# Neighborhood-attention encoder layer with expert-choice mixture of experts, two inputs

A Trainium2 kernel in raw Bass, and a series of changes to it. Each change is traced through the code, then its result is given.

The kernel runs two trunks of 512 tokens through RMS norm, windowed attention in four groups of four heads, an output projection added to `xh`, and a router. Both trunks then share 16 experts, whose gathered rows pass through gate, up and down products and are scatter-added into `h_dram`, after which a final norm writes `y`. Weight pairs stream through four slots: the sync queue loads `raw`, the scalar engine copies a high part, the vector engine subtracts to get the rest, and the tensor engine forms three products. Each engine has its own hand-ordered instruction stream, and counting semaphores such as `high_done`, `rest_done`, `pair_used`, `h_done` and `ys_done` order them. PSUM banks are reused between stages, with banks 4 and 5 serving the V projection, the attention values, the output products, the logits and the `down` accumulation.

## The inputs

The reference program's inputs, by name, type and shape:

~~~text
x_prompt: float32 [1, 512, 1024]
x_sample: float32 [1, 512, 1024]
norm_mix_g: float32 [1, 1024]
norm_ffn_g: float32 [1, 1024]
final_norm_g: float32 [1024]
na_w_qkv: float32 [1, 1024, 3072]
na_rpb: float32 [1, 16, 15, 31]
na_w_o: float32 [1, 1024, 1024]
pool_w: float32 [0, 4, 256, 256]
pool_scale: float32 [0, 1024]
gla_w_in: float32 [0, 1024, 3104]
gla_w_gate_f: float32 [0, 16, 512]
gla_b_gate_f: float32 [0, 512]
gla_w_gate_b: float32 [0, 16, 512]
gla_b_gate_b: float32 [0, 512]
gla_norm_g: float32 [0, 1024]
gla_w_o: float32 [0, 1024, 1024]
router_w: float32 [1, 1024, 16]
moe_w_gate: float32 [1, 16, 1024, 2048]
moe_w_up: float32 [1, 16, 1024, 2048]
moe_w_down: float32 [1, 16, 2048, 1024]
~~~

## The kernel

This version passes the check below.

~~~python
import numpy as np
import concourse.bass as bass
from concourse import mybir
from contextlib import ExitStack
F32 = mybir.dt.float32
F32R = mybir.dt.float32r
U32 = mybir.dt.uint32
ALU = mybir.AluOpType
ACT = mybir.ActivationFunctionType
AX = mybir.AxisListType
P = 128
D = 1024
T = 512
TRUNKS = 2
GRID_W = 64
ROWS = T // GRID_W
KW = 16
KH = 8
HEADS = 16
HD = D // HEADS
E = 16
CAP = 2 * T // E
F = 2048
EPS = 1e-6
MASKED = -1e30
KC = D // P
TILES = T // P
QCOLS = GRID_W // TILES
WIN = 2 * P
WIN_COL = [min(max(QCOLS * i - KW // 2, 0), GRID_W - WIN // ROWS) for i in range(TILES)]
KIND = [0, 1, 1, 2]
GROUP = 4
GROUPS = HEADS // GROUP
GC = GROUP * HD
SLOTS = 4
PAIR = 2048
HALF = F // 2
BANK = 512
FRONT_Q = TRUNKS * GROUPS
GU_PAIRS = 8
D_PAIRS = 4
HT_AFTER = 6
def encoder_kernel(nc, x, g_mix, g_ffn, g_fin, w_qkv, bias, w_o, router_w, w_gate, w_up, w_down, identity, y):
    h_dram = nc.dram_tensor("h_rows", [TRUNKS * T, D], F32).ap()
    u_dram = nc.dram_tensor("u_rows", [TRUNKS * T, D], F32).ap()
    wqkv_v = w_qkv.rearrange("(k p) n -> p k n", p=P)
    wo_v = w_o.rearrange("(k p) n -> p k n", p=P)
    with ExitStack() as ctx:
        def sb(name, shape, dt=F32):
            return ctx.enter_context(nc.sbuf_tensor(name, shape, dt))
        def sem(name):
            return ctx.enter_context(nc.semaphore(name))
        raw = sb("raw", [P, SLOTS, PAIR])
        w_high = sb("w_high", [P, SLOTS, PAIR], F32R)
        w_rest = sb("w_rest", [P, SLOTS, PAIR], F32R)
        xh = sb("xh", [P, TILES, D])
        arena = sb("arena", [P, TILES, D])
        ut_high = sb("ut_high", [P, KC * T], F32R)
        ut_rest = sb("ut_rest", [P, KC * T], F32R)
        qz = sb("qz", [P, 2, 2, T])
        kt = sb("kt", [P, 2, T])
        v = sb("v", [P, TILES, GC])
        v_off = sb("v_off", [P, TILES - 1, GC])
        bias_sb = sb("bias_sb", [P, 2, 3, WIN])
        o = sb("o", [P, TILES, GC])
        ot_high = sb("ot_high", [P, 2, T], F32R)
        ot_rest = sb("ot_rest", [P, 2, T], F32R)
        grow = sb("grow", [P, D])
        ident = sb("ident", [P, P])
        rw = sb("rw", [P, KC, E])
        aff = sb("aff", [P, TILES, TRUNKS * E])
        lg = sb("lg", [P, TILES, E])
        ssq = sb("ssq", [P, 24])
        var = sb("var", [P, 24])
        sdev = sb("sdev", [P, 24])
        rstd = sb("rstd", [P, 24])
        newt = sb("newt", [P, 3, 24])
        mx = sb("mx", [P, 2, TILES])
        nmx = sb("nmx", [P, 2, TILES])
        psum_row = sb("psum_row", [P, 2, TILES])
        rinv = sb("rinv", [P, 2, TILES])
        lstat = sb("lstat", [P, TRUNKS, 3, TILES])
        topv = sb("topv", [TRUNKS * E, CAP])
        topi = sb("topi", [TRUNKS * E, CAP], U32)
        topt = sb("topt", [TRUNKS * E, 3, CAP], U32)
        gv = sb("gv", [TRUNKS * E, 2, CAP])
        gi = sb("gi", [TRUNKS * E, 2, CAP])
        gate_w = sb("gate_w", [P, E])
        rows = sb("rows", [P, E], U32)
        scores = arena[:, 0:2, :].rearrange("p s (i k) -> p s i k", i=TILES)
        pt = arena[:, 2:4, :]
        affw = arena[0:TRUNKS * E, 0, 0:T]
        xg = xh[:, 0, :]
        silu = xh[:, 1, :]
        hid = xh[:, 2, :]
        ys = xh[:, 3, :]
        xt_high = ut_high[:, 0:D]
        xt_rest = ut_rest[:, 0:D]
        ht_high = ut_high[:, D:2 * D]
        ht_rest = ut_rest[:, D:2 * D]
        ps = ctx.enter_context(nc.psum_tensor("ps", [P, 8 * BANK], F32))
        def bank(b, n=1):
            return ps[:, b * BANK:(b + n) * BANK]
        const_in = sem("const_in")
        bias_in = [sem(f"bias_in{s}") for s in range(2)]
        x_in = sem("x_in")
        grow_in = sem("grow_in")
        raw_in = [sem(f"raw_in{j}") for j in range(SLOTS)]
        voff_in = sem("voff_in")
        h_out = sem("h_out")
        u_out = sem("u_out")
        gathered = sem("gathered")
        scattered = sem("scattered")
        h_in = [sem(f"h_in{c}") for c in range(TRUNKS)]
        y_out = sem("y_out")
        high_done = sem("high_done")
        rest_done = sem("rest_done")
        pair_used = sem("pair_used")
        zeros_done = sem("zeros_done")
        ssq_done = sem("ssq_done")
        var_done = sem("var_done")
        sdev_done = sem("sdev_done")
        norm_step = sem("norm_step")
        xs_done = sem("xs_done")
        xt_front = sem("xt_front")
        uth_done = sem("uth_done")
        utr_done = sem("utr_done")
        q_done, k_done, v_done = sem("q_done"), sem("k_done"), sem("v_done")
        s_mm = sem("s_mm")
        max_done = sem("max_done")
        nmx_done = sem("nmx_done")
        exp_done = sem("exp_done")
        pt_mm = sem("pt_mm")
        pt_act, pt_dve = sem("pt_act"), sem("pt_dve")
        pv_mm = sem("pv_mm")
        rinv_done = sem("rinv_done")
        o_done = sem("o_done")
        ot_mm = sem("ot_mm")
        oth_done, otr_done = sem("oth_done"), sem("otr_done")
        wo_mm = sem("wo_mm")
        h_done = sem("h_done")
        rt_mm = sem("rt_mm")
        rt_copied = sem("rt_copied")
        rt_used = sem("rt_used")
        lg_step = sem("lg_step")
        lexp_done = sem("lexp_done")
        aff_done = sem("aff_done")
        afft_mm = sem("afft_mm")
        top_step = sem("top_step")
        top_done = sem("top_done")
        route_mm = sem("route_mm")
        route_done = sem("route_done")
        xt_mm, xth_done, xtr_done = sem("xt_mm"), sem("xth_done"), sem("xtr_done")
        silu_done, hid_done = sem("silu_done"), sem("hid_done")
        ht_mm, hth_done, htr_done = sem("ht_mm"), sem("hth_done"), sem("htr_done")
        ys_done = sem("ys_done")
        fin_done = sem("fin_done")
        block = ctx.enter_context(nc.Block())
        def body_q(e, i):
            return FRONT_Q + GU_PAIRS // SLOTS + (2 * (GU_PAIRS + D_PAIRS) // SLOTS) * e + i // SLOTS
        @block.sync
        def _(sp):
            sp.dma_start(ident[:, :], identity).then_inc(const_in, 16)
            sp.dma_start(rw[:, :, :], router_w.rearrange("(k p) e -> p k e", p=P)).then_inc(const_in, 16)
            def load(q, j, src, first=False):
                if not first:
                    sp.wait_ge(rest_done, SLOTS * (q - 1) + j + 1)
                sp.dma_start(raw[:, j, :].rearrange("p (k n) -> p k n", k=src.shape[1]), src).then_inc(raw_in[j], 16)
            def load_group(G, g, j, first=False):
                if j < 3:
                    load(G, j, wqkv_v[:, :, bass.ds(j * D + g * GC, GC)], first)
                else:
                    load(G, j, wo_v[:, bass.ds(2 * g, 2), :], first)
            def load_bias(G, g, hh, first=False):
                if not first:
                    sp.wait_ge(max_done, TILES * (GROUP * G + hh - 1))
                sp.dma_start(bias_sb[:, hh % 2, :, :].rearrange("p a k -> p (a k)"),
                             bias[bass.ds((g * GROUP + hh) * P, P), :]).then_inc(bias_in[hh % 2], 16)
            def load_gate_up(e, h, q_of, lo=0, hi=GU_PAIRS):
                for jj in range(lo, hi):
                    src = (w_gate, w_up)[jj % 2]
                    rows_ = src[bass.ds(e * D + (jj // 2) * 2 * P, 2 * P), h * HALF:(h + 1) * HALF]
                    load(q_of(jj), jj % SLOTS, rows_.rearrange("(k p) n -> p k n", p=P))
            def load_down(e, h, q_of):
                for jj in range(D_PAIRS):
                    rows_ = w_down[bass.ds(e * F + h * HALF + jj * 2 * P, 2 * P), :]
                    load(q_of(jj), jj % SLOTS, rows_.rearrange("(k p) n -> p k n", p=P))
            def group(G, g, load_next, first=False):
                load_bias(G, g, 0, first)
                load_bias(G, g, 1, first)
                load_next()
                load_bias(G, g, 2)
                load_bias(G, g, 3)
            def next_pairs(G, g):
                return lambda: [load_group(G, g, j) for j in range(SLOTS)]
            for j in range(SLOTS):
                load_group(0, 0, j, first=True)
            group(0, 0, next_pairs(1, 1), first=True)
            with sp.Fori(1, GROUPS - 1) as g:
                group(g, g, next_pairs(g + 1, g + 1))
            group(GROUPS - 1, GROUPS - 1, next_pairs(GROUPS, 0))
            with sp.Fori(0, GROUPS - 1) as g:
                group(g + GROUPS, g, next_pairs(g + GROUPS + 1, g + 1))
            first_q = lambda i: FRONT_Q + i // SLOTS
            group(2 * GROUPS - 1, GROUPS - 1, lambda: load_gate_up(0, 0, first_q, 0, SLOTS))
            load_gate_up(0, 0, first_q, SLOTS, GU_PAIRS)
            with sp.Fori(0, E - 1) as e:
                at = lambda s: lambda i: body_q(e, s + i)
                load_gate_up(e, 1, at(0))
                load_down(e, 0, at(GU_PAIRS))
                load_gate_up(e + 1, 0, at(GU_PAIRS + D_PAIRS))
                load_down(e, 1, at(2 * GU_PAIRS + D_PAIRS))
            at = lambda s: lambda i: body_q(E - 1, s + i)
            load_gate_up(E - 1, 1, at(0))
            load_down(E - 1, 0, at(GU_PAIRS))
            load_down(E - 1, 1, at(GU_PAIRS + D_PAIRS))
            sp.wait_ge(scattered, 16 * E)
            sp.dma_start(xh[:, :, :], h_dram[0:T, :].rearrange("(i p) d -> p i d", p=P)).then_inc(h_in[0], 16)
            sp.dma_start(arena[:, :, :], h_dram[T:2 * T, :].rearrange("(i p) d -> p i d", p=P)).then_inc(h_in[1], 16)
            for c, buf in enumerate((xh, arena)):
                for i in range(TILES):
                    sp.wait_ge(fin_done, c * TILES + i + 1)
                    sp.dma_start(y[c * T + i * P:c * T + (i + 1) * P, :], buf[:, i, :]).then_inc(y_out, 16)
            sp.wait_ge(y_out, 16 * TRUNKS * TILES)
        @block.gpsimd
        def _(pool):
            def load_grow(g):
                pool.dma_start(grow[:, :], g.broadcast_to([P, D])).then_inc(grow_in, 16)
            nc.gpsimd.memset(qz[HD:P, 0, :, :], 0.0).then_inc(zeros_done, 1)
            nc.gpsimd.memset(qz[0:HD, 1, :, :], 0.0).then_inc(zeros_done, 1)
            for b in range(TRUNKS):
                if b:
                    pool.wait_ge(xs_done, TILES * 2 * b)
                    pool.wait_ge(h_out, 16 * b)
                pool.dma_start(xh[:, :, :], x[b * T:(b + 1) * T, :].rearrange("(i p) d -> p i d", p=P)).then_inc(x_in, 16)
                load_grow(g_mix)
                pool.wait_ge(xs_done, TILES * (2 * b + 1))
                load_grow(g_ffn)
                pool.wait_ge(h_done, GROUPS * TILES * (b + 1))
                pool.dma_start(h_dram[b * T:(b + 1) * T, :].rearrange("(i p) d -> p i d", p=P), xh[:, :, :]).then_inc(h_out, 16)
                pool.wait_ge(xs_done, TILES * 2 * (b + 1))
                pool.dma_start(u_dram[b * T:(b + 1) * T, :].rearrange("(i p) d -> p i d", p=P), arena[:, :, :]).then_inc(u_out, 16)
            load_grow(g_fin)
            def gather(e):
                pool.indirect_dma_start(xg, None, u_dram, bass.IndirectOffsetOnAxis(ap=rows[:, e:e + 1], axis=0)).then_inc(gathered, 16)
            pool.wait_ge(u_out, 16 * TRUNKS)
            pool.wait_ge(h_out, 16 * TRUNKS)
            pool.wait_ge(route_done, 1)
            gather(0)
            for e in range(E):
                if e + 1 < E:
                    pool.wait_ge(xt_mm, e + 1)
                    gather(e + 1)
                pool.wait_ge(ys_done, e + 1)
                if e:
                    pool.wait_ge(scattered, 16 * e)
                pool.indirect_dma_start(h_dram, bass.IndirectOffsetOnAxis(ap=rows[:, e:e + 1], axis=0), ys, None,
                                        compute_op=ALU.add).then_inc(scattered, 16)
            pool.wait_ge(scattered, 16 * E)
        @block.scalar
        def _(act):
            def high(q, j):
                act.wait_ge(raw_in[j], 16 * (q + 1))
                if not (isinstance(q, int) and q == 0):
                    act.wait_ge(pair_used, SLOTS * (q - 1) + j + 1)
                nc.scalar.copy(w_high[:, j, :], raw[:, j, :]).then_inc(high_done, 1)
            def squares(c, src, junk):
                for i in range(TILES):
                    nc.scalar.activation(junk(i), src[:, i, :], ACT.Square, accum_out=ssq[:, TILES * c + i:TILES * c + i + 1]).then_inc(ssq_done, 1)
                act.wait_ge(var_done, c + 1)
                nc.scalar.activation(sdev[:, TILES * c:TILES * (c + 1)], var[:, TILES * c:TILES * (c + 1)], ACT.Sqrt).then_inc(sdev_done, 1)
            def exponentials(A, s):
                act.wait_ge(nmx_done, A + 1)
                for i in range(TILES):
                    nc.scalar.activation(scores[:, s, i, :], scores[:, s, i, :], ACT.Exp, bias=nmx[:, s, i:i + 1],
                                         accum_out=psum_row[:, s, i:i + 1]).then_inc(exp_done, 1)
            def copy_pt(A, s):
                act.wait_ge(pt_mm, A + 1)
                nc.scalar.copy(pt[:, s, 512:1024], bank(3)).then_inc(pt_act, 1)
            def group(G):
                act.wait_ge(pair_used, SLOTS * G + 1)
                for m in range(2):
                    for half in range(2):
                        part = slice(HD * half, HD * (half + 1))
                        nc.scalar.mul(qz[part, half, m, :], bank(m)[part, :], HD ** -0.5).then_inc(q_done, 1)
                act.wait_ge(pair_used, SLOTS * G + 3)
                nc.scalar.copy(v[:, :, :].rearrange("p i n -> p (i n)"), bank(4, 2)).then_inc(v_done, 1)
                act.wait_ge(v_done, G + 1)
                act.dma_start(v_off[0:HD, :, :], v[HD:P, 0:TILES - 1, :]).then_inc(voff_in, 16)
                act.dma_start(v_off[HD:P, :, :], v[0:HD, 1:TILES, :]).then_inc(voff_in, 16)
                high(G, 3)
                exponentials(GROUP * G, 0)
                high(G + 1, 0)
                exponentials(GROUP * G + 1, 1)
                copy_pt(GROUP * G, 0)
                high(G + 1, 1)
                exponentials(GROUP * G + 2, 0)
                copy_pt(GROUP * G + 1, 1)
                high(G + 1, 2)
                exponentials(GROUP * G + 3, 1)
                copy_pt(GROUP * G + 2, 0)
                copy_pt(GROUP * G + 3, 1)
                for f in range(2):
                    act.wait_ge(ot_mm, 2 * G + f + 1)
                    nc.scalar.copy(ot_high[:, f, :], bank(f)).then_inc(oth_done, 1)
            for b in range(TRUNKS):
                act.wait_ge(x_in, 16 * (b + 1))
                if b:
                    act.wait_ge(u_out, 16 * b)
                squares(2 * b, xh, lambda i: arena[:, i, :])
                for kc in range(KC):
                    act.wait_ge(xt_front, KC * b + kc + 1)
                    nc.scalar.copy(ut_high[:, kc * T:(kc + 1) * T], bank(kc % 2)).then_inc(uth_done, 1)
                if b == 0:
                    for j in range(3):
                        high(0, j)
                with act.Fori(0, GROUPS) as g:
                    group(g + GROUPS * b)
                act.wait_ge(h_done, GROUPS * TILES * (b + 1))
                squares(2 * b + 1, xh, lambda i: arena[:, i, :])
                for kc in range(KC):
                    act.wait_ge(rt_mm, KC * b + kc + 1)
                    if kc >= 2:
                        act.wait_ge(rt_used, KC * b + kc - 1)
                    nc.scalar.copy(kt[:, kc % 2, :], bank(kc % 2)).then_inc(rt_copied, 1)
                act.wait_ge(lg_step, 2 * (b + 1))
                nc.scalar.activation(lg[:, :, :], lg[:, :, :], ACT.Exp).then_inc(lexp_done, 1)
            def step_silu(s, used_by_gate_up):
                act.wait_ge(pair_used, used_by_gate_up)
                nc.scalar.activation(silu, bank(0, 2), ACT.Silu).then_inc(silu_done, 1)
            def rows_high(e):
                act.wait_ge(xt_mm, e + 1)
                nc.scalar.copy(xt_high, bank(6, 2)).then_inc(xth_done, 1)
            def hidden_high(s):
                act.wait_ge(ht_mm, s + 1)
                nc.scalar.copy(ht_high, bank(6, 2)).then_inc(hth_done, 1)
            def result(e, used_by_down):
                act.wait_ge(pair_used, used_by_down)
                act.wait_ge(scattered, 16 * e)
                nc.scalar.activation(ys, bank(4, 2), ACT.Copy, scale=gate_w[:, bass.ds(e, 1)]).then_inc(ys_done, 1)
            def highs(q_of, lo, hi):
                for i in range(lo, hi):
                    high(q_of(i), i % SLOTS)
            first_q = lambda i: FRONT_Q + i // SLOTS
            high(first_q(3), 3)
            rows_high(0)
            highs(first_q, 4, GU_PAIRS)
            step_silu(0, SLOTS * FRONT_Q + GU_PAIRS)
            last = lambda e: (lambda i: body_q(e, i))
            highs(last(0), 0, HT_AFTER)
            hidden_high(0)
            with act.Fori(0, E - 1) as e:
                highs(last(e), HT_AFTER, 12)
                step_silu(2 * e + 1, SLOTS * body_q(e, 0) + 8)
                rows_high(e + 1)
                highs(last(e), 12, 12 + HT_AFTER)
                hidden_high(2 * e + 1)
                highs(last(e), 12 + HT_AFTER, 24)
                step_silu(2 * e + 2, SLOTS * body_q(e, 0) + 20)
                highs(last(e + 1), 0, HT_AFTER)
                hidden_high(2 * e + 2)
                result(e, SLOTS * body_q(e, 0) + 24)
            highs(last(E - 1), HT_AFTER, 12)
            step_silu(2 * E - 1, SLOTS * body_q(E - 1, 0) + 8)
            highs(last(E - 1), 12, 16)
            hidden_high(2 * E - 1)
            result(E - 1, SLOTS * body_q(E - 1, 0) + 16)
            for c, buf in enumerate((xh, arena)):
                act.wait_ge(h_in[c], 16)
                squares(4 + c, buf, lambda i: raw[:, 2 * c + i // 2, (i % 2) * D:(i % 2 + 1) * D])
        @block.vector
        def _(dve):
            def rest(q, j):
                dve.wait_ge(high_done, SLOTS * q + j + 1)
                nc.vector.tensor_tensor(w_rest[:, j, :], raw[:, j, :], w_high[:, j, :].bitcast(F32), ALU.subtract).then_inc(rest_done, 1)
            def one_over_rms(c):
                cols = slice(TILES * c, TILES * (c + 1))
                dve.wait_ge(ssq_done, TILES * (c + 1))
                nc.vector.tensor_scalar(var[:, cols], ssq[:, cols], 1.0 / D, EPS, ALU.mult, ALU.add).then_inc(var_done, 1)
                dve.wait_ge(sdev_done, c + 1)
                n = 5 * c
                nc.vector.reciprocal(newt[:, 0, cols], sdev[:, cols]).then_inc(norm_step, 1)
                dve.wait_ge(norm_step, n + 1)
                nc.vector.tensor_tensor(newt[:, 1, cols], newt[:, 0, cols], newt[:, 0, cols], ALU.mult).then_inc(norm_step, 1)
                dve.wait_ge(norm_step, n + 2)
                nc.vector.tensor_tensor(newt[:, 2, cols], newt[:, 1, cols], var[:, cols], ALU.mult).then_inc(norm_step, 1)
                dve.wait_ge(norm_step, n + 3)
                nc.vector.tensor_scalar(newt[:, 1, cols], newt[:, 2, cols], -0.5, 1.5, ALU.mult, ALU.add).then_inc(norm_step, 1)
                dve.wait_ge(norm_step, n + 4)
                nc.vector.tensor_tensor(rstd[:, cols], newt[:, 0, cols], newt[:, 1, cols], ALU.mult).then_inc(norm_step, 1)
                dve.wait_ge(norm_step, n + 5)
            def normalise(c, dst, src, i, done):
                nc.vector.scalar_tensor_tensor(out=dst[:, i, :], in0=src[:, i, :], scalar=rstd[:, TILES * c + i:TILES * c + i + 1],
                                               in1=grow[:, :], op0=ALU.mult, op1=ALU.mult).then_inc(done, 1)
            def biased(A, G, s, hh):
                dve.wait_ge(s_mm, A + 1)
                dve.wait_ge(bias_in[hh % 2], 16 * (2 * G + hh // 2 + 1))
                nc.vector.memset(nmx[:, s, :], 0.0)
                base = (6, 0)[s]
                for i in range(TILES):
                    nc.vector.tensor_tensor_reduce(out=scores[:, s, i, :], in0=ps[:, base * BANK + i * WIN:base * BANK + (i + 1) * WIN],
                                                   in1=bias_sb[:, hh % 2, KIND[i], :], scale=1.0, scalar=-3e38, op0=ALU.add,
                                                   op1=ALU.max, accum_out=mx[:, s, i:i + 1]).then_inc(max_done, 1)
                dve.wait_ge(max_done, TILES * (A + 1))
                nc.vector.tensor_scalar(nmx[:, s, :], mx[:, s, :], -1.0, None, ALU.mult).then_inc(nmx_done, 1)
            def copy_pt(A, s):
                dve.wait_ge(pt_mm, A + 1)
                nc.vector.tensor_copy(pt[:, s, 0:512], bank(2)).then_inc(pt_dve, 1)
            def output(A, s, hh):
                nc.vector.reciprocal(rinv[:, s, :], psum_row[:, s, :]).then_inc(rinv_done, 1)
                dve.wait_ge(rinv_done, A + 1)
                dve.wait_ge(pv_mm, A + 1)
                nc.vector.tensor_tensor(o[:, :, hh * HD:(hh + 1) * HD],
                                        bank(4 + s)[:, 0:TILES * HD].rearrange("p (i n) -> p i n", i=TILES),
                                        rinv[:, s, :].rearrange("p (i a) -> p i a", a=1).broadcast_to([P, TILES, HD]), ALU.mult).then_inc(o_done, 1)
            def group(G):
                A = GROUP * G
                dve.wait_ge(pair_used, SLOTS * G + 2)
                nc.vector.tensor_copy(kt[:, :, :].rearrange("p m t -> p (m t)"), bank(2, 2)).then_inc(k_done, 1)
                rest(G, 3)
                biased(A, G, 0, 0)
                rest(G + 1, 0)
                biased(A + 1, G, 1, 1)
                copy_pt(A, 0)
                output(A, 0, 0)
                rest(G + 1, 1)
                biased(A + 2, G, 0, 2)
                copy_pt(A + 1, 1)
                output(A + 1, 1, 1)
                rest(G + 1, 2)
                biased(A + 3, G, 1, 3)
                copy_pt(A + 2, 0)
                output(A + 2, 0, 2)
                copy_pt(A + 3, 1)
                output(A + 3, 1, 3)
                for f in range(2):
                    dve.wait_ge(oth_done, 2 * G + f + 1)
                    nc.vector.tensor_tensor(ot_rest[:, f, :], bank(f), ot_high[:, f, :].bitcast(F32), ALU.subtract).then_inc(otr_done, 1)
                for i in range(TILES):
                    if i + 1 < TILES:
                        dve.wait_ge(wo_mm, (TILES - 1) * G + i + 1)
                    else:
                        dve.wait_ge(pair_used, SLOTS * (G + 1))
                    nc.vector.tensor_tensor(xh[:, i, :], bank(4 + 2 * (i % 2), 2), xh[:, i, :], ALU.add).then_inc(h_done, 1)
            for b in range(TRUNKS):
                one_over_rms(2 * b)
                dve.wait_ge(grow_in, 16 * (2 * b + 1))
                for i in range(TILES):
                    normalise(2 * b, arena, xh, i, xs_done)
                for kc in range(KC):
                    dve.wait_ge(uth_done, KC * b + kc + 1)
                    nc.vector.tensor_tensor(ut_rest[:, kc * T:(kc + 1) * T], bank(kc % 2),
                                            ut_high[:, kc * T:(kc + 1) * T].bitcast(F32), ALU.subtract).then_inc(utr_done, 1)
                if b == 0:
                    for j in range(3):
                        rest(0, j)
                with dve.Fori(0, GROUPS) as g:
                    group(g + GROUPS * b)
                one_over_rms(2 * b + 1)
                dve.wait_ge(grow_in, 16 * (2 * b + 2))
                for i in range(TILES):
                    normalise(2 * b + 1, arena, xh, i, xs_done)
                dve.wait_ge(rt_used, KC * (b + 1))
                logits = bank(4, 4).rearrange("p (i n) -> p i n", i=TILES)[:, :, 0:E]
                spread = lambda a: a.rearrange("p (i a) -> p i a", a=1).broadcast_to([P, TILES, E])
                nc.vector.tensor_reduce(lstat[:, b, 0, :], logits, AX.X, ALU.max).then_inc(lg_step, 1)
                dve.wait_ge(lg_step, 2 * b + 1)
                nc.vector.tensor_tensor(lg[:, :, :], logits, spread(lstat[:, b, 0, :]), ALU.subtract).then_inc(lg_step, 1)
                dve.wait_ge(lexp_done, b + 1)
                nc.vector.tensor_reduce(lstat[:, b, 1, :], lg[:, :, :], AX.X, ALU.add).then_inc(aff_done, 1)
                dve.wait_ge(aff_done, 3 * b + 1)
                nc.vector.reciprocal(lstat[:, b, 2, :], lstat[:, b, 1, :]).then_inc(aff_done, 1)
                dve.wait_ge(aff_done, 3 * b + 2)
                nc.vector.tensor_tensor(aff[:, :, b * E:(b + 1) * E], lg[:, :, :], spread(lstat[:, b, 2, :]), ALU.mult).then_inc(aff_done, 1)
                if b == 0:
                    dve.wait_ge(u_out, 16)
                    dve.wait_ge(aff_done, 3)
            count = 0
            def link(instruction):
                nonlocal count
                count += 1
                instruction.then_inc(top_step, 1)
                dve.wait_ge(top_step, count)
            dve.wait_ge(u_out, 32)
            dve.wait_ge(afft_mm, 1)
            link(nc.vector.tensor_copy(affw.rearrange("e (r i c) -> e r i c", r=ROWS, i=TILES),
                                       bank(0)[0:TRUNKS * E, :].rearrange("e (i c r) -> e r i c", i=TILES, r=ROWS)))
            for k in range(CAP // 8):
                best = topv[:, 8 * k:8 * k + 8]
                link(nc.vector.max(best, affw))
                link(nc.vector.max_index(topi[:, 8 * k:8 * k + 8], best, affw))
                if k + 1 < CAP // 8:
                    link(nc.vector.match_replace(affw, best, affw, -1.0))
            link(nc.vector.tensor_scalar(topt[:, 0, :], topi[:, :], GRID_W - 1, ROWS.bit_length() - 1, ALU.bitwise_and, ALU.logical_shift_left))
            link(nc.vector.tensor_scalar(topt[:, 1, :], topi[:, :], GRID_W.bit_length() - 1, None, ALU.logical_shift_right))
            link(nc.vector.tensor_tensor(topt[:, 2, :], topt[:, 0, :], topt[:, 1, :], ALU.bitwise_or))
            for k in range(2):
                nc.vector.tensor_copy(gv[:, k, :], topv[:, :]).then_inc(top_done, 1)
                nc.vector.tensor_copy(gi[:, k, :], topt[:, 2, :]).then_inc(top_done, 1)
            dve.wait_ge(route_mm, 1)
            link(nc.vector.tensor_copy(gate_w[0:CAP, :], bank(1)[0:CAP, 0:E]))
            link(nc.vector.tensor_copy(gate_w[CAP:P, :], bank(1)[CAP:P, E:2 * E]))
            link(nc.vector.tensor_copy(rows[0:CAP, :], bank(1)[0:CAP, 2 * E:3 * E]))
            nc.vector.tensor_scalar(rows[CAP:P, :], bank(1)[CAP:P, 3 * E:4 * E], float(T), None, ALU.add).then_inc(route_done, 1)
            def step_hidden(s):
                dve.wait_ge(silu_done, s + 1)
                nc.vector.tensor_tensor(hid, bank(2, 2), silu, ALU.mult).then_inc(hid_done, 1)
            def rows_rest(e):
                dve.wait_ge(xth_done, e + 1)
                nc.vector.tensor_tensor(xt_rest, bank(6, 2), xt_high.bitcast(F32), ALU.subtract).then_inc(xtr_done, 1)
            def hidden_rest(s):
                dve.wait_ge(hth_done, s + 1)
                nc.vector.tensor_tensor(ht_rest, bank(6, 2), ht_high.bitcast(F32), ALU.subtract).then_inc(htr_done, 1)
            def rests(q_of, lo, hi):
                for i in range(lo, hi):
                    rest(q_of(i), i % SLOTS)
            first_q = lambda i: FRONT_Q + i // SLOTS
            rest(first_q(3), 3)
            rows_rest(0)
            rests(first_q, 4, GU_PAIRS)
            step_hidden(0)
            last = lambda e: (lambda i: body_q(e, i))
            with dve.Fori(0, E - 1) as e:
                rests(last(e), 0, HT_AFTER)
                hidden_rest(2 * e)
                rests(last(e), HT_AFTER, 12)
                step_hidden(2 * e + 1)
                rows_rest(e + 1)
                rests(last(e), 12, 12 + HT_AFTER)
                hidden_rest(2 * e + 1)
                rests(last(e), 12 + HT_AFTER, 24)
                step_hidden(2 * e + 2)
            rests(last(E - 1), 0, HT_AFTER)
            hidden_rest(2 * E - 2)
            rests(last(E - 1), HT_AFTER, 12)
            step_hidden(2 * E - 1)
            rests(last(E - 1), 12, 16)
            hidden_rest(2 * E - 1)
            dve.wait_ge(grow_in, 16 * 5)
            for c, buf in enumerate((xh, arena)):
                one_over_rms(4 + c)
                for i in range(TILES):
                    normalise(4 + c, buf, buf, i, fin_done)
        @block.tensor
        def _(pe):
            def products(terms):
                for part in range(3):
                    for out, lh, lr, rh, rr, start, stop in terms:
                        lhs, rhs = ((lh, rh), (lh, rr), (lr, rh))[part]
                        done = nc.tensor.matmul(out, lhs, rhs, start=start and part == 0, stop=stop and part == 2)
                return done
            def w(j, lo, n):
                return w_high[:, j, lo:lo + n], w_rest[:, j, lo:lo + n]
            def project_t(G, j, first_bank):
                pe.wait_ge(rest_done, SLOTS * G + j + 1)
                for kc in range(KC):
                    for m in range(2):
                        last = products([(bank(first_bank + m), *w(j, kc * GC + m * P, P),
                                          ut_high[:, kc * T:(kc + 1) * T], ut_rest[:, kc * T:(kc + 1) * T], kc == 0, kc == KC - 1)])
                last.then_inc(pair_used, 1)
            def attention_scores(A, s, hh):
                base = (6, 0)[s]
                for i in range(TILES):
                    lo = WIN_COL[i] * ROWS
                    last = nc.tensor.matmul(ps[:, base * BANK + i * WIN:base * BANK + (i + 1) * WIN],
                                            qz[:, hh % 2, hh // 2, i * P:(i + 1) * P], kt[:, hh // 2, lo:lo + WIN], start=True, stop=True)
                last.then_inc(s_mm, 1)
            def attention_values(A, G, s, hh):
                pe.wait_ge(exp_done, TILES * (A + 1))
                for i in range(TILES):
                    for c in range(2):
                        at = 2 * BANK + i * WIN + c * P
                        last = nc.tensor.transpose(ps[:, at:at + P], scores[:, s, i, c * P:(c + 1) * P], ident[:, :])
                last.then_inc(pt_mm, 1)
                pe.wait_ge(pt_dve, A + 1)
                pe.wait_ge(pt_act, A + 1)
                if hh >= 2:
                    pe.wait_ge(o_done, A - 1)
                if hh == 0:
                    pe.wait_ge(voff_in, 32 * (G + 1))
                for i in range(TILES):
                    row = WIN_COL[i] * ROWS
                    for c in range(2):
                        vals = v_off[:, row // P + c, hh * HD:(hh + 1) * HD] if row % P else v[:, row // P + c, hh * HD:(hh + 1) * HD]
                        last = nc.tensor.matmul(bank(4 + s)[:, i * HD:(i + 1) * HD], pt[:, s, i * WIN + c * P:i * WIN + (c + 1) * P],
                                                vals, start=c == 0, stop=c == 1)
                last.then_inc(pv_mm, 1)
            def group(G, b):
                A = GROUP * G
                project_t(G, 0, 0)
                project_t(G, 1, 2)
                pe.wait_ge(rest_done, SLOTS * G + 3)
                pe.wait_ge(h_done, TILES * G)
                for i in range(TILES):
                    for kc in range(KC):
                        at = kc * T + i * P
                        last = products([(ps[:, 4 * BANK + i * GC:4 * BANK + (i + 1) * GC], ut_high[:, at:at + P], ut_rest[:, at:at + P],
                                          *w(2, kc * GC, GC), kc == 0, kc == KC - 1)])
                last.then_inc(pair_used, 1)
                pe.wait_ge(q_done, 4 * (G + 1))
                pe.wait_ge(k_done, G + 1)
                attention_scores(A, 0, 0)
                attention_scores(A + 1, 1, 1)
                attention_values(A, G, 0, 0)
                attention_scores(A + 2, 0, 2)
                attention_values(A + 1, G, 1, 1)
                attention_scores(A + 3, 1, 3)
                attention_values(A + 2, G, 0, 2)
                attention_values(A + 3, G, 1, 3)
                pe.wait_ge(o_done, A + 4)
                for f in range(2):
                    for i in range(TILES):
                        last = nc.tensor.transpose(bank(f)[:, i * P:(i + 1) * P], o[:, i, f * P:(f + 1) * P], ident[:, :])
                    last.then_inc(ot_mm, 1)
                pe.wait_ge(otr_done, 2 * (G + 1))
                pe.wait_ge(rest_done, SLOTS * G + 4)
                for i in range(TILES):
                    if i >= 2:
                        pe.wait_ge(h_done, TILES * G + i - 1)
                    for f in range(2):
                        last = products([(bank(4 + 2 * (i % 2) + n), ot_high[:, f, i * P:(i + 1) * P], ot_rest[:, f, i * P:(i + 1) * P],
                                          *w(3, f * D + n * BANK, BANK), f == 0, f == 1) for n in range(2)])
                    last.then_inc(wo_mm if i + 1 < TILES else pair_used, 1)
            pe.wait_ge(const_in, 32)
            pe.wait_ge(zeros_done, 2)
            for b in range(TRUNKS):
                pe.wait_ge(xs_done, TILES * (2 * b + 1))
                for kc in range(KC):
                    if kc >= 2:
                        pe.wait_ge(utr_done, KC * b + kc - 1)
                    for i in range(TILES):
                        last = nc.tensor.transpose(bank(kc % 2)[:, i * P:(i + 1) * P], arena[:, i, kc * P:(kc + 1) * P], ident[:, :])
                    last.then_inc(xt_front, 1)
                pe.wait_ge(utr_done, KC * (b + 1))
                with pe.Fori(0, GROUPS) as g:
                    group(g + GROUPS * b, b)
                pe.wait_ge(xs_done, TILES * (2 * b + 2))
                def router(kc):
                    pe.wait_ge(rt_copied, KC * b + kc + 1)
                    for i in range(TILES):
                        last = nc.tensor.matmul(bank(4 + i)[:, 0:E], kt[:, kc % 2, i * P:(i + 1) * P], rw[:, kc, :],
                                                start=kc == 0, stop=kc == KC - 1)
                    last.then_inc(rt_used, 1)
                for kc in range(KC):
                    if kc >= 2:
                        pe.wait_ge(rt_copied, KC * b + kc - 1)
                    for i in range(TILES):
                        last = nc.tensor.transpose(bank(kc % 2)[:, i * P:(i + 1) * P], arena[:, i, kc * P:(kc + 1) * P], ident[:, :])
                    last.then_inc(rt_mm, 1)
                    if kc:
                        router(kc - 1)
                router(KC - 1)
            pe.wait_ge(aff_done, 3 * TRUNKS)
            for i in range(TILES):
                last = nc.tensor.transpose(bank(0)[0:TRUNKS * E, i * P:(i + 1) * P], aff[:, i, :], ident[:, :])
            last.then_inc(afft_mm, 1)
            pe.wait_ge(top_done, 4)
            for k, table in enumerate((gv, gi)):
                last = nc.tensor.transpose(bank(1)[:, k * 2 * E:(k + 1) * 2 * E], table[:, :, :].rearrange("e a s -> e (a s)"),
                                           ident[0:TRUNKS * E, 0:TRUNKS * E])
            last.then_inc(route_mm, 1)
            def rows_t(e, before):
                pe.wait_ge(gathered, 16 * (e + 1))
                if before is not None:
                    pe.wait_ge(htr_done, before)
                for kc in range(KC):
                    last = nc.tensor.transpose(bank(6, 2)[:, kc * P:(kc + 1) * P], xg[:, kc * P:(kc + 1) * P], ident[:, :])
                last.then_inc(xt_mm, 1)
            def gate_up(s, q_of):
                for i in range(GU_PAIRS):
                    j = i % SLOTS
                    pe.wait_ge(rest_done, SLOTS * q_of(i) + j + 1)
                    for k in range(2):
                        kc = 2 * (i // 2) + k
                        at = slice(kc * P, (kc + 1) * P)
                        last = products([(bank(2 * (i % 2) + n), xt_high[:, at], xt_rest[:, at], *w(j, k * HALF + n * BANK, BANK),
                                          kc == 0, kc == KC - 1) for n in range(2)])
                    last.then_inc(pair_used, 1)
            def down(s, h, q_of, lo):
                pe.wait_ge(htr_done, s + 1)
                for i in range(lo, lo + D_PAIRS):
                    j = i % SLOTS
                    pe.wait_ge(rest_done, SLOTS * q_of(i) + j + 1)
                    for k in range(2):
                        c = 2 * (i - lo) + k
                        at = slice(c * P, (c + 1) * P)
                        last = products([(bank(4 + n), ht_high[:, at], ht_rest[:, at], *w(j, k * D + n * BANK, BANK),
                                          h == 0 and c == 0, h == 1 and c == 7) for n in range(2)])
                    last.then_inc(pair_used, 1)
            def hidden_t(s):
                pe.wait_ge(hid_done, s + 1)
                for c in range(HALF // P):
                    last = nc.tensor.transpose(bank(6, 2)[:, c * P:(c + 1) * P], hid[:, c * P:(c + 1) * P], ident[:, :])
                last.then_inc(ht_mm, 1)
            rows_t(0, None)
            pe.wait_ge(xtr_done, 1)
            gate_up(0, lambda i: FRONT_Q + i // SLOTS)
            hidden_t(0)
            with pe.Fori(0, E - 1) as e:
                at = lambda s: lambda i: body_q(e, s + i)
                gate_up(2 * e + 1, at(0))
                rows_t(e + 1, 2 * e + 1)
                pe.wait_ge(ys_done, e)
                down(2 * e, 0, at(0), 8)
                pe.wait_ge(xtr_done, e + 2)
                hidden_t(2 * e + 1)
                gate_up(2 * e + 2, at(12))
                down(2 * e + 1, 1, at(0), 20)
                hidden_t(2 * e + 2)
            at = lambda s: lambda i: body_q(E - 1, s + i)
            gate_up(2 * E - 1, at(0))
            pe.wait_ge(ys_done, E - 1)
            down(2 * E - 2, 0, at(0), 8)
            hidden_t(2 * E - 1)
            down(2 * E - 1, 1, at(0), 12)
def bias_layout(rpb):
    q, k = np.arange(P), np.arange(WIN)
    out = []
    for i in (0, 1, 3):
        qc, kcol = QCOLS * i + q // ROWS, WIN_COL[i] + k // ROWS
        start = np.clip(qc - KW // 2, 0, GRID_W - KW)
        inside = (kcol[None] >= start[:, None]) & (kcol[None] < start[:, None] + KW)
        dr = (k % ROWS)[None] - (q % ROWS)[:, None] + KH - 1
        dc = np.where(inside, kcol[None] - qc[:, None] + KW - 1, 0)
        out.append(np.where(inside[None], rpb[:, dr, dc], np.float32(MASKED)))
    return np.ascontiguousarray(np.stack(out, 2).reshape(HEADS * P, 3 * WIN))
def kernel(x_prompt, x_sample, norm_mix_g, norm_ffn_g, final_norm_g, na_w_qkv, na_rpb, na_w_o, pool_w, pool_scale,
           gla_w_in, gla_w_gate_f, gla_b_gate_f, gla_w_gate_b, gla_b_gate_b, gla_norm_g, gla_w_o,
           router_w, moe_w_gate, moe_w_up, moe_w_down):
    import concourse.bacc as bacc
    from concourse.bass_utils import run_bass_kernel_spmd
    by_column = lambda a: np.asarray(a).reshape(ROWS, GRID_W, D).transpose(1, 0, 2).reshape(T, D)
    by_row = lambda a: np.ascontiguousarray(a.reshape(GRID_W, ROWS, D).transpose(1, 0, 2).reshape(1, T, D))
    arrays = {
        "x": np.concatenate([by_column(x_prompt), by_column(x_sample)]),
        "g_mix": np.asarray(norm_mix_g).reshape(1, D),
        "g_ffn": np.asarray(norm_ffn_g).reshape(1, D),
        "g_fin": np.asarray(final_norm_g).reshape(1, D),
        "w_qkv": np.asarray(na_w_qkv)[0],
        "bias": bias_layout(np.asarray(na_rpb)[0]),
        "w_o": np.asarray(na_w_o)[0],
        "router_w": np.asarray(router_w)[0],
        "w_gate": np.asarray(moe_w_gate).reshape(E * D, F),
        "w_up": np.asarray(moe_w_up).reshape(E * D, F),
        "w_down": np.asarray(moe_w_down).reshape(E * F, D),
        "identity": np.eye(P, dtype=np.float32),
    }
    nc = bacc.Bacc("TRN2", target_bir_lowering=False, num_devices=1)
    args = {n: nc.dram_tensor(n, a.shape, mybir.dt.from_np(a.dtype), kind="ExternalInput").ap() for n, a in arrays.items()}
    y = nc.dram_tensor("y", (TRUNKS * T, D), F32, kind="ExternalOutput").ap()
    encoder_kernel(nc, *[args[n] for n in arrays], y)
    got = run_bass_kernel_spmd(nc, [arrays], core_ids=[0]).results[0]["y"]
    return by_row(got[:T]), by_row(got[T:])
~~~

## The check

Each version is built for the chip and then run in the instruction-level simulator with its race detector on. The run must end, and the outputs must be finite and agree with the reference within bounds. A version can fail by a data race (a PSUM bank conflict among them), a semaphore race, a deadlock, NaN or inf, wrong values, a read of memory that it has not written, or a refusal by the build. The simulator fills memory that was never written with NaN and refuses most reads of bytes that still belong to an earlier tile.

## Change 1, to the kernel above

~~~diff
--- before.py
+++ after.py
@@ -111,6 +111,7 @@
         u_out = sem("u_out")
         gathered = sem("gathered")
         scattered = sem("scattered")
+        ys_free = sem("ys_free")
         h_in = [sem(f"h_in{c}") for c in range(TRUNKS)]
         y_out = sem("y_out")
         high_done = sem("high_done")
@@ -236,13 +237,14 @@
                 load_grow(g_mix)
                 pool.wait_ge(xs_done, TILES * (2 * b + 1))
                 load_grow(g_ffn)
-                pool.wait_ge(h_done, GROUPS * TILES * (b + 1))
+                pool.wait_ge(h_done, GROUPS * TILES * (b + 1) + TILES)
                 pool.dma_start(h_dram[b * T:(b + 1) * T, :].rearrange("(i p) d -> p i d", p=P), xh[:, :, :]).then_inc(h_out, 16)
                 pool.wait_ge(xs_done, TILES * 2 * (b + 1))
                 pool.dma_start(u_dram[b * T:(b + 1) * T, :].rearrange("(i p) d -> p i d", p=P), arena[:, :, :]).then_inc(u_out, 16)
             load_grow(g_fin)
             def gather(e):
                 pool.indirect_dma_start(xg, None, u_dram, bass.IndirectOffsetOnAxis(ap=rows[:, e:e + 1], axis=0)).then_inc(gathered, 16)
+            pool.sem_inc(ys_free, 1)
             pool.wait_ge(u_out, 16 * TRUNKS)
             pool.wait_ge(h_out, 16 * TRUNKS)
             pool.wait_ge(route_done, 1)
@@ -251,9 +253,10 @@
                 if e + 1 < E:
                     pool.wait_ge(xt_mm, e + 1)
                     gather(e + 1)
-                pool.wait_ge(ys_done, e + 1)
                 if e:
                     pool.wait_ge(scattered, 16 * e)
+                    pool.sem_inc(ys_free, 1)
+                pool.wait_ge(ys_done, e + 2)
                 pool.indirect_dma_start(h_dram, bass.IndirectOffsetOnAxis(ap=rows[:, e:e + 1], axis=0), ys, None,
                                         compute_op=ALU.add).then_inc(scattered, 16)
             pool.wait_ge(scattered, 16 * E)
@@ -303,6 +306,7 @@
                 for f in range(2):
                     act.wait_ge(ot_mm, 2 * G + f + 1)
                     nc.scalar.copy(ot_high[:, f, :], bank(f)).then_inc(oth_done, 1)
+            act.sem_inc(ys_done, 1)
             for b in range(TRUNKS):
                 act.wait_ge(x_in, 16 * (b + 1))
                 if b:
@@ -316,7 +320,7 @@
                         high(0, j)
                 with act.Fori(0, GROUPS) as g:
                     group(g + GROUPS * b)
-                act.wait_ge(h_done, GROUPS * TILES * (b + 1))
+                act.wait_ge(h_done, GROUPS * TILES * (b + 1) + TILES)
                 squares(2 * b + 1, xh, lambda i: arena[:, i, :])
                 for kc in range(KC):
                     act.wait_ge(rt_mm, KC * b + kc + 1)
@@ -336,7 +340,7 @@
                 nc.scalar.copy(ht_high, bank(6, 2)).then_inc(hth_done, 1)
             def result(e, used_by_down):
                 act.wait_ge(pair_used, used_by_down)
-                act.wait_ge(scattered, 16 * e)
+                act.wait_ge(ys_free, e + 1)
                 nc.scalar.activation(ys, bank(4, 2), ACT.Copy, scale=gate_w[:, bass.ds(e, 1)]).then_inc(ys_done, 1)
             def highs(q_of, lo, hi):
                 for i in range(lo, hi):
@@ -442,6 +446,7 @@
                     else:
                         dve.wait_ge(pair_used, SLOTS * (G + 1))
                     nc.vector.tensor_tensor(xh[:, i, :], bank(4 + 2 * (i % 2), 2), xh[:, i, :], ALU.add).then_inc(h_done, 1)
+            dve.sem_inc(h_done, TILES)
             for b in range(TRUNKS):
                 one_over_rms(2 * b)
                 dve.wait_ge(grow_in, 16 * (2 * b + 1))
@@ -590,7 +595,7 @@
                 project_t(G, 0, 0)
                 project_t(G, 1, 2)
                 pe.wait_ge(rest_done, SLOTS * G + 3)
-                pe.wait_ge(h_done, TILES * G)
+                pe.wait_ge(h_done, TILES * (G + 1))
                 for i in range(TILES):
                     for kc in range(KC):
                         at = kc * T + i * P
@@ -616,7 +621,7 @@
                 pe.wait_ge(rest_done, SLOTS * G + 4)
                 for i in range(TILES):
                     if i >= 2:
-                        pe.wait_ge(h_done, TILES * G + i - 1)
+                        pe.wait_ge(h_done, TILES * (G + 1) + i - 1)
                     for f in range(2):
                         last = products([(bank(4 + 2 * (i % 2) + n), ot_high[:, f, i * P:(i + 1) * P], ot_rest[:, f, i * P:(i + 1) * P],
                                           *w(3, f * D + n * BANK, BANK), f == 0, f == 1) for n in range(2)])
~~~

The change adds a semaphore `ys_free` that replaces `result`'s wait on `scattered`, gives `h_done` and `ys_done` starting credits of `TILES` and 1, and raises several waits on them. Two things are to be checked: whether `result` reads banks 4 and 5 before the next expert's `down` overwrites them, and whether each `h_done` wait is met only after the residual adds it stands for.

`act.sem_inc(ys_done, 1)` heads the scalar engine's stream while `pe.wait_ge(ys_done, e)` keeps its number, so from e = 1 it is met by e - 1 results. Past it, `down(2 * e, 0, at(0), 8)` starts with pair 8, which needs `rest_done`, and through it `high_done`, at 49 + 24e. That copy is in `highs(last(e), HT_AFTER, 12)`, behind the `result` that closes the scalar engine's pass before, with the 2048-column copies of pairs 6 and 7 between. The Trainium skill's PSUM page makes the ScalarE queue strict FIFO, so banks 4 and 5 are read first. Pair 8 of expert E - 1, after the loop, stands behind expert E - 2's `result` likewise. The scatter's wait at `e + 2` still asks for e + 1 results, and `ys_free` reaches e + 1 only after `scattered` has reached 16e, so `ys` is guarded as before.

`h_done` opens at 4 and gains four per group. `TILES * (G + 1)` therefore means 4G adds, every earlier group. `TILES * (G + 1) + i - 1` means i - 1 adds of group G: tile 0 before banks 4 and 5 are reused, tile 1 before 6 and 7. `GROUPS * TILES * (b + 1) + TILES` means 16 or 32 adds, whole trunks. Each wait stands for its adds.

Verdict: it passes the check.

Result: the version passed the check.

## Change 2, to the kernel above

~~~diff
--- before.py
+++ after.py
@@ -590,7 +590,7 @@
                 project_t(G, 0, 0)
                 project_t(G, 1, 2)
                 pe.wait_ge(rest_done, SLOTS * G + 3)
-                pe.wait_ge(h_done, TILES * G)
+                pe.wait_ge(h_done, TILES * (G + 1))
                 for i in range(TILES):
                     for kc in range(KC):
                         at = kc * T + i * P
~~~

The change raises the tensor engine's wait on `h_done` before the V projection in `group` from `TILES * G` to `TILES * (G + 1)`. Two things are to be checked: whether `h_done` can reach the awaited count before that projection runs in each group, and whether the previous group's residual adds have read banks 4 and 5 before the projection writes them.

`h_done` starts at 0 and gains one per residual add, four per group, in the last loop of the vector engine's `group`. Those adds wait on `wo_mm` or on `dve.wait_ge(pair_used, SLOTS * (G + 1))`, posted by output products that the tensor engine issues after the V projection. At G = 0 the wait asks for 4, and the only adds that could supply them are group 0's own.

By then the Q and K projections have brought `pair_used` to 2. The scalar engine has done its four `q_done` multiplies and stands at `act.wait_ge(pair_used, SLOTS * G + 3)`, asking for 3, which the V projection's last matmul would post. Behind it is `high(G, 3)`, so `high_done` stays at 3, and the vector engine, with K copied, stands in `rest(G, 3)` asking for 4. Tensor waits for vector, vector for scalar, scalar for tensor.

The projection writes 4 × 256 columns from `4 * BANK`, banks 4 and 5. A count of 4(G + 1) includes all 4G earlier adds, so nothing would be overwritten early, but group 0 never gets past the wait.

Verdict: it deadlocks.

Result: the version deadlocked.

~~~text
DeadlockException: Deadlock detected!
simulate(): machine quiescent with 42 timeline(s) still parked — deadlock:
  core 0 I-1415: parked on SemWait { wait: SyncWait { sync_type: semaphore, id: 117, ant_name: Some("high_done"), wait_mode: sem_ge_reg, wait_value: None, wait_reg: Some("DVE_tmp_1412") }, receive_overhead_ns: 7 }
  core 0 I-1417: parked on DeviceAcquire { device: Engine { engine: DVE, component: WAIT_STAGE }, role: OTHER, parts: DeviceParts { mask: 65535, mode: 0 } }
  core 0 I-2230: parked on DeviceAcquire { device: Engine { engine: PE, component: WAIT_STAGE }, role: OTHER, parts: DeviceParts { mask: 65535, mode: 0 } }
  core 0 I-2230: parked on SemWait { wait: SyncWait { sync_type: semaphore, id: 146, ant_name: Some("h_done"), wait_mode: sem_ge_reg, wait_value: None, wait_reg: Some("PE_tmp_2227") }, receive_overhead_ns: 29 }
[cut]
~~~

## Change 3, on top of change 1

~~~diff
--- before.py
+++ after.py
@@ -705,7 +705,7 @@
                 at = lambda s: lambda i: body_q(e, s + i)
                 gate_up(2 * e + 1, at(0))
                 rows_t(e + 1, 2 * e + 1)
-                pe.wait_ge(ys_done, e)
+                pe.wait_ge(ys_done, e + 1)
                 down(2 * e, 0, at(0), 8)
                 pe.wait_ge(xtr_done, e + 2)
                 hidden_t(2 * e + 1)
@@ -714,7 +714,7 @@
                 hidden_t(2 * e + 2)
             at = lambda s: lambda i: body_q(E - 1, s + i)
             gate_up(2 * E - 1, at(0))
-            pe.wait_ge(ys_done, E - 1)
+            pe.wait_ge(ys_done, E)
             down(2 * E - 2, 0, at(0), 8)
             hidden_t(2 * E - 1)
             down(2 * E - 1, 1, at(0), 12)
~~~

The change raises by one the tensor engine's two waits on `ys_done` that precede the first `down` of an expert, to `e + 1` in the loop and `E` after it. Two things are to be checked: whether `ys_done` can reach each count without needing the `down` that the wait holds back, and whether `result` has read banks 4 and 5 before that `down` overwrites them.

In the version it starts from, `ys_done` opens at 1, so `e + 1` asks for e results and `E` for 15. At e = 0 the opening increment is enough. Otherwise the last result counted is expert e - 1's. It waits for `pair_used` at 40 + 24e, complete when the tensor engine's pass e - 1 has done its second `down`, and stands behind `hidden_high`, fed by the `hidden_t` that ends that pass. Also ahead of it are the copies of pairs 0 to 5 of expert e; pairs 4 and 5 need `pair_used` at 41 + 24e and 42 + 24e, the first two pairs of `gate_up(2 * e + 1, at(0))`, issued before the wait. Its `ys_free` count of e is the opening increment at e = 1 and otherwise follows the scatter of expert e - 2. The final wait has the same sources with e = 15, so every count is reached with the `down` still held.

`result` reads `bank(4, 2)`, and its `.then_inc(ys_done, 1)` is on that activation; the Trainium skill's PSUM page says such updates fire on completion. The overwriting matmul, `h == 0 and c == 0`, is issued only after e completed results, expert e - 1's read included.

Verdict: it passes the check.

Result: the version passed the check.
